# A change to a kernel

A Trainium2 kernel in raw Bass. Each change is traced through the code before it is run; then its result is given, and at the end why.

## The inputs

From the reference program:

~~~python
D_MODEL = 1024
BATCH = 1
SEQ = 512
DEPTH = 2
HEAD_DIM = 64
NSA_HEADS = 4
NSA_KV_HEADS = 1
CMP_LEN = 32
CMP_STRIDE = 16
CMP_HIDDEN = 128
SEL_BLOCK = 64
SEL_TOP = 16
NSA_WINDOW = 512
MLA_HEADS = 4
MLA_Q_RANK = 256
MLA_KV_RANK = 128
MLA_NOPE = 64
MLA_ROPE = 32
MLA_V = 64
ROPE_THETA = 10000.0
SWA_HEADS = 8
SWA_KV_HEADS = 1
SWA_WINDOW = 128
REL_BUCKETS = 32
REL_MAX_DIST = 512
N_BIAS_HEADS = NSA_HEADS + SWA_HEADS
Q_BLOCK = 128
NORM_EPS = 1e-6
NEG = -1e30
BIG = 1e9
W_A = NSA_HEADS * HEAD_DIM
W_B = MLA_HEADS * MLA_V
W_C = SWA_HEADS * HEAD_DIM
D_MIX = W_A + W_B + W_C
A_Q = NSA_HEADS * HEAD_DIM
A_KV = 6 * NSA_KV_HEADS * HEAD_DIM
A_GATE = 3 * NSA_HEADS
B_CQ = MLA_Q_RANK
B_CKV = MLA_KV_RANK
B_KR = MLA_ROPE
C_Q = SWA_HEADS * HEAD_DIM
C_KV = 2 * SWA_KV_HEADS * HEAD_DIM
IN_SIZES = (A_Q, A_KV, A_GATE, B_CQ, B_CKV, B_KR, C_Q, C_KV, D_MIX)
D_IN = A_Q + A_KV + A_GATE + B_CQ + B_CKV + B_KR + C_Q + C_KV + D_MIX
D_MIX_2 = D_MODEL
D_POOL = D_MIX_2 // 2
def setup_inputs(seed=0):
    out = dict(first_inputs(seed))
    for name, value in second_inputs(seed + 1).items():
        if name != "x":
            out[name + "_2"] = value
    return out
def setup_inputs(seed=0):
    import zlib
    import numpy as np
    out = dict(_drawn_inputs(seed))
    spreads = {}
    factors = {'swa_sinks': 4.89, 'pool_scale_2': 8.0, 'hgrn_norm_g_2': 8.0}
    for name, (base, spread) in spreads.items():
        noise = np.random.default_rng([zlib.crc32(name.encode()), seed]).standard_normal(out[name].shape)
        drawn = base * np.exp(spread * noise) if base else spread * noise
        out[name] = __import__('jax').numpy.asarray(drawn.astype(out[name].dtype))
    for name, factor in factors.items():
        out[name] = (out[name] * factor).astype(out[name].dtype)
    return out
~~~

## The kernel

This version passes the check below. Parts that the changes do not touch are left out, as marked.

~~~python
import math
from contextlib import ExitStack
import numpy as np
import concourse.bass as bass
from concourse import mybir
ALU = mybir.AluOpType
ACT = mybir.ActivationFunctionType
AX_X = mybir.AxisListType.X
F32 = mybir.dt.float32
F32R = mybir.dt.float32r
P = 128
T = 512
D = 1024
DC = D // P
NT = T // P
DEPTH = 2
HD = 64
A_HEADS, B_HEADS, C_HEADS = 4, 4, 8
CMP_LEN, CMP_STRIDE = 32, 16
NCMP = T // CMP_STRIDE - 1
ROPE = 32
# ... lines 22 to 27 left out
FF = ((8 * D // 3 + 127) // 128) * 128
FC = FF // P
KH = FC // 2
ALPHA = (2.0 * DEPTH) ** 0.25
HH = 4
POOL_WINDOWS = (2, 4, 8, 16)
PADT = max(POOL_WINDOWS)
(C_QA, C_KSLC, C_KWIN, C_V, C_CMP, C_CQ, C_CKV, C_KR, C_QC, C_KC, C_GATE, C_Z, N_IN) = (
    0, 2, 3, 4, 5, 6, 8, 9, 10, 14, 15, 16, 24)
D_U, D_Q, D_F, D_V, D_G, N_IN2 = 0, 4, 8, 12, 16, 20
S_GPRE, S_GPOST, S_QN, S_KVN, S_SINK, S_PE = 0, 8, 16, 18, 19, 27
S_UQ = S_PE + CMP_LEN
# ... lines 40 to 44 left out
Q_LNG, Q_LNB, Q_PS, Q_HG, Q_LB, Q_FIRST, Q_NOTFIRST, Q_PW = 0, 24, 48, 52, 53, 61, 62, 63
N_S2 = Q_PW + HH * P
# ... lines 47 to 52 left out
RAW_RING = 4
HL_RING = 2
# ... lines 55 to 64 stand in the diff
        self.base, at = {}, 0
        for name, n in phases:
# ... lines 67 to 76 stand in the diff
        sp.dma_start(self.raw[:, u, 0:w], src[bass.ds(layer * self.n[name] + i, 1)].rearrange("o p k -> (o p) k")
                     ).then_inc(self.w_loaded[u], 16)
    def start(self, sp):
        for u in range(RAW_RING):
            self.fetch(sp, self.names[0], 0, u, u)
def load_weights(sp, st, l, name):
    n, base = st.n[name], st.base[name]
    with sp.Fori(1, n // UNROLL) as j:
        for u in range(UNROLL):
            sp.wait_ge(st.w_split, l * st.per_layer + base + j * UNROLL + u + 1)
            st.fetch(sp, name, l, j * UNROLL + u, u)
    after = st.names.index(name) + 1
    nxt, layer = (st.names[after], l) if after < len(st.names) else (st.names[0], l * -1 + (DEPTH - 1))
# ... lines 90 to 133 stand in the diff
        count[0] += 1
        ins.then_inc(sem, 1)
        eng.wait_ge(sem, count[0])
    return link
class Kit:
    def __init__(self, nc, ctx, dram):
        self.nc, self.sem_ctx, self.d = nc, ctx, dram
        self.groups = {}
# ... lines 142 to 149 left out
    def sems(self, tag, names):
        if tag not in self.groups:
            g, nums = {}, []
            for n in names:
                g[n] = self.sem_ctx.enter_context(self.nc.semaphore(f"{tag}_{n}"))
                nums.append(g[n].num)
            runs = []
            for n in sorted(nums):
                if runs and runs[-1].stop == n:
                    runs[-1] = range(runs[-1].start, n + 1)
                else:
                    runs.append(range(n, n + 1))
            self.groups[tag] = (g, runs)
        return self.groups[tag][0]
# ... lines 164 to 173 stand in the diff
    with ExitStack() as ctx:
        def sb(name, shape):
            return ctx.enter_context(nc.sbuf_tensor(name, shape, F32))
# ... lines 177 to 184 left out
        block = ctx.enter_context(nc.Block())
        @block.sync
        def _(sp):
            for dst, src in ((rel, "rel"), (hot, "hot"), (msk, "msk"), (kit.k1, "k1")):
                sp.dma_start(dst[:], d[src]).then_inc(s["loaded"], 16)
            sp.dma_start(kit.x[:], d["x"]).then_inc(s["x_loaded"], 16)
            kit.stream.start(sp)
            sp.wait_ge(s["vec_made"], 2)
            sp.dma_start(d["scratch"], vec[:]).then_inc(s["stored"], 16)
            sp.wait_ge(s["stored"], 16)
            src = d["scratch"]
            sp.dma_start(ha[:], bass.AP(src.tensor, src.offset, [[1, P], [2 * T, A_HEADS], [1, 896]])
                         ).then_inc(s["read_a"], 16)
            sp.dma_start(hc[:], bass.AP(src.tensor, src.offset + A_HEADS * 2 * T + 256,
                                        [[1, P], [2 * T, C_HEADS], [1, 256]])).then_inc(s["read_c"], 16)
# ... lines 200 to 205 stand in the diff
                          ).then_inc(s["vec_mm"], 1)
            ex = kit.k1[:, K_EX:K_EX + P]
            pe.wait_ge(s["read_a"], 16)
            for h in range(A_HEADS):
                pe.matmul(bank[2 + h % 2][:], ex, ha[:, h, 0:T], start=True, stop=True).then_inc(s["turned"], 1)
                for n in range(NT):
                    at = 415 - P * n
                    mm = pe.matmul(bank[4 + h % 2][:, n * 32:n * 32 + NCMP], ex,
# ... lines 214 to 241 left out
                              .rearrange("p (a b) -> p a b", a=2)).then_inc(s["kept"], 1)
# ... lines 243 to 249 stand in the diff
        s = kit.sems("in1", DENSE + ("small", "sq_made", "sq_summed", "ln_made", "rstd_made", "hn_made", "xhi_made",
                                     "xlo_made"))
        block = ctx.enter_context(nc.Block())
        @block.sync
        def _(sp):
            load_weights(sp, st, l, "w_in")
        @block.scalar
        def _(a):
# ... lines 258 to 267 left out
            for c in range(DC):
                a.wait_ge(s["hn_made"], c + 1)
                a.activation(kit.xh[:, c, :], hn[:, c, :], ACT.Copy).then_inc(s["xhi_made"], 1)
# ... lines 271 to 277 stand in the diff
        @block.vector
        def _(v):
            v.wait_ge(s["small"], 32)
            v.wait_ge(s["rstd_made"], 1)
            for c in range(DC):
                v.scalar_tensor_tensor(hn[:, c, :], kit.x[:, c, :], kit.s1[:, S_GPRE + c:S_GPRE + c + 1], rs[:, 1, :],
                                       ALU.mult, ALU.mult).then_inc(s["hn_made"], 1)
                if c >= 1:
                    v.wait_ge(s["xhi_made"], c)
                    v.tensor_tensor(kit.xl[:, c - 1, :], hn[:, c - 1, :], kit.xh[:, c - 1, :].bitcast(F32), ALU.subtract
                                    ).then_inc(s["xlo_made"], 1)
# ... lines 289 to 304 stand in the diff
def phase_prepare(kit):
    nc, bank, proj, s1, k1 = kit.nc, kit.bank, kit.proj, kit.s1, kit.k1
    with ExitStack() as ctx:
        def sb(name, shape):
            return ctx.enter_context(nc.sbuf_tensor(name, shape, F32))
# ... lines 310 to 320 left out
        block = ctx.enter_context(nc.Block())
# ... lines 322 to 461 left out
        def _(g):
            kit.clear(g, "in1")
# ... lines 464 to 490 left out
def phase_attention(kit):
    nc, bank, proj = kit.nc, kit.bank, kit.proj
# ... lines 493 to 506 left out
    with ExitStack() as ctx:
        def sb(name, shape):
            return ctx.enter_context(nc.sbuf_tensor(name, shape, F32))
        lg = sb("lg", [P, L_RING, T])
        pt = sb("pt", [P, PT_RING, T])
# ... lines 512 to 518 left out
        SB, TB, OB, XB = bank[0:2], bank[2:4], bank[4:6], bank[6:8]
        ident = kit.k1[:, K_ID:K_ID + P]
        block = ctx.enter_context(nc.Block())
# ... lines 522 to 603 left out
                    v.tensor_tensor_reduce(lg[:, i % L_RING, 0:u["width"]], SB[i % 2][:, 0:u["width"]], bias(u), -1.0,
                                           start, ALU.add, ALU.min, negm[:, i:i + 1]).then_inc(s["logits"], 1)
# ... lines 606 to 653 left out
        def _(a):
            for i in range(NU + TURN_LAG):
                if i < NU:
# ... lines 657 to 661 left out
                    if u["kind"] == "swa":
                        a.activation(es[:, i:i + 1], kit.s1[:, S_SINK + u["h"]:S_SINK + u["h"] + 1], ACT.Exp,
                                     bias=negm[:, i:i + 1]).then_inc(s["sinks"], 1)
# ... lines 665 to 672 left out
        def _(g):
            kit.clear(g, "prep")
# ... lines 675 to 681 stand in the diff
        s = kit.sems("out1", OUT1_SEMS)
        block = ctx.enter_context(nc.Block())
        mixed = kit.proj[:, C_Z:C_Z + DC, :]
        @block.sync
        def _(sp):
            load_weights(sp, st, l, "w_out")
        @block.scalar
        def _(a):
            for c in range(DC):
                a.activation(kit.xh[:, c, :], mixed[:, c, :], ACT.Copy).then_inc(s["mhi_made"], 1)
# ... lines 692 to 698 stand in the diff
            for c in range(DC):
                if c >= 2:
                    a.wait_ge(s["sq_summed"], c - 1)
# ... lines 702 to 707 left out
        def _(v):
            for c in range(DC):
# ... lines 710 to 716 stand in the diff
                                       ALU.mult, ALU.mult).then_inc(s["scaled"], 1)
            for c in range(DC):
                v.wait_ge(s["scaled"], c + 1)
# ... lines 720 to 728 stand in the diff
                          ).then_inc(s["sq_summed"], 1)
        @block.gpsimd
        def _(g):
            kit.clear(g, "att")
def phase_leave(kit, tags):
    st = kit.stream
    with kit.nc.Block() as block:
        @block.sync
        def _(sp):
            wait_stream_end(sp, st)
    with kit.nc.Block() as block:
        @block.gpsimd
# ... lines 741 to 801 stand in the diff
                    g.tensor_tensor(hm[:, f, :], sg[:, f, :], ub[:, f, :], ALU.mult).then_inc(s["h_made"], 1)
                    g.wait_ge(s["hhi_made"], j * 2 + f + 1)
                    at = bass.ds(j * 2 + f, 1)
                    g.tensor_tensor(hl[:, at, :].rearrange("p o t -> p (o t)"), hm[:, f, :],
                                    hh[:, at, :].rearrange("p o t -> p (o t)").bitcast(F32), ALU.subtract
# ... lines 807 to 827 stand in the diff
        @block.gpsimd
        def _(g):
# ... lines 830 to 897 stand in the diff
            load_weights(sp, st, l, "w_in_2")
# ... lines 899 to 919 stand in the diff
    W = HH * T
    with ExitStack() as ctx:
        def sb(name, shape):
            return ctx.enter_context(nc.sbuf_tensor(name, shape, F32))
        bb = sb("bb", [P, W])
# ... lines 925 to 939 stand in the diff
                             "lev_mm", "acc_made", "at_made", "v_turned", "v_kept", "qe_exp", "qe_made", "kd_made",
# ... lines 941 to 946 left out
        LNLB, LNOM, DIF = 3, 4, 5
# ... lines 948 to 950 left out
        block = ctx.enter_context(nc.Block())
# ... lines 952 to 1094 left out
                v.tensor_tensor(xl_, el_, kl_, ALU.mult).then_inc(s["x_made"], 1)
                v.tensor_tensor(xr_, er_, qr_, ALU.mult).then_inc(s["x_made"], 1)
# ... lines 1097 to 1138 left out
        def _(pe):
# ... lines 1140 to 1187 left out
            for n in range(NT):
                if n >= 1:
                    pe.wait_ge(s["st_made"], 1 if n == 1 else 1 + HH * (n - 1))
                for h in range(HH):
                    out = bank[n][:, h * P:(h + 1) * P]
                    mm = pe.matmul(out, vrow[:, n, h, :], at[:, n, h, :], start=True, stop=n == 0)
                    if n:
                        mm = pe.matmul(out, sta[:, n - 1, h, :], q[:, cols(h, n)], start=False, stop=True)
# ... lines 1196 to 1201 left out
            for c in range(HH):
                if c >= 2:
                    pe.wait_ge(s["hi_made"], c - 1)
                pe.matmul(bank[4 + c % 2][:], kit.s2[:, Q_PW + c * P:Q_PW + (c + 1) * P], p2[:, D_U + c, :],
                          start=True, stop=True).then_inc(s["p_mm"], 1)
# ... lines 1207 to 1214 stand in the diff
                u = p2[:, D_U + i, :]
                link(g.tensor_tensor(pl[:, 0, PADT + 1:], u[:, 1:], u[:, :T - 1], ALU.add))
# ... lines 1217 to 1221 left out
                link(g.tensor_scalar(m[:, PADT:], m[:, PADT:], 1.0 / w, None, ALU.mult))
# ... lines 1223 to 1237 stand in the diff
    with ctx:
        kit = Kit(nc, ctx, dram)
        def sb(c, name, shape, dt=F32):
            return c.enter_context(nc.sbuf_tensor(name, shape, dt))
        kit.bank = [ctx.enter_context(nc.psum_tensor(f"bank{i}", [P, T], F32)) for i in range(8)]
        kit.x = sb(ctx, "x", [P, DC, T])
        kit.xh = sb(ctx, "xh", [P, DC, T], F32R)
        kit.xl = sb(ctx, "xl", [P, DC, T], F32R)
        kit.ones = sb(ctx, "ones", [P, P])
        kit.eps = sb(ctx, "eps", [P, 2])
        with ExitStack() as c1:
# ... lines 1249 to 1257 left out
            kit.sems("out1", OUT1_SEMS)
# ... lines 1259 to 1275 left out
                phase_out1(kit, l)
# ... lines 1277 to 1308 stand in the diff
    r = lambda a, n: np.arange(a, a + n)
    pad = lambda n: np.full(n, -1)
    kv = [r(o[1] + i * HD, HD) for i in range(6)]
    kr = r(o[5], ROPE)
# ... lines 1313 to 1362 left out
def tiles(w, kp=DC):
# ... lines 1364 to 1366 left out
def by_partition(v):
    return v.reshape(v.shape[0], -1, P).transpose(0, 2, 1)
def layouts(i):
    k1, k2, hot, msk, flags = shape_constants()
    L = DEPTH
    w_in = np.concatenate([i["w_in"], np.zeros((L, D, 1), np.float32)], axis=2)[:, :, in_columns()]
# ... lines 1373 to 1376 left out
    s1 = np.concatenate([
        by_partition(i["norm_pre"]), by_partition(i["norm_post"]), by_partition(i["mla_q_norm"]),
        by_partition(i["mla_kv_norm"]), np.broadcast_to(i["swa_sinks"][:, None, :], (L, P, C_HEADS)), pe, uq,
# ... lines 1380 to 1389 stand in the diff
        u = tiles(i[f"ffn{k}_up_2"]).reshape(L, FC, 1, P, DC * P)
        return np.concatenate([g, u], axis=2).reshape(-1, P, DC * P)
# ... lines 1392 to 1394 left out
        "w_in_2": tiles(i["w_in_2"]), "w_out_2": tiles(i["w_out_2"]), "up1": up(1), "up2": up(2),
        "down1": tiles(i["ffn1_down_2"], KH), "down2": tiles(i["ffn2_down_2"], KH),
    }
def program(nc, arrays, stop=None):
    dram = {}
    for name, a in arrays.items():
        dram[name] = nc.dram_tensor(f"in_{name}", a.shape, F32, kind="ExternalInput").ap()
    dram["scratch"] = nc.dram_tensor("bias_by_distance", (A_HEADS + C_HEADS, 2 * T), F32, kind="Internal").ap()
    dram["out"] = nc.dram_tensor("out", (P, DC, T), F32, kind="ExternalOutput").ap()
# ... lines 1404 to 1413 left out
~~~

## The check

Each version is built for the chip and then run in the instruction-level simulator with its race detector on. The run must end, and the outputs must be finite and agree with the reference within bounds. A version can fail by a data race, a semaphore race, a deadlock, NaN or inf, wrong values, a read of memory that it has not written, or a refusal by the build. The simulator fills memory that was never written with NaN and refuses most reads of bytes that still belong to an earlier tile. The race detector takes semaphore waits and drains, with what follows from them, as order. Queue order serves between TensorE's matmuls and transposes, except in the row-tile case below; on another engine it does not order a compute instruction's write after an earlier compute instruction's read, whatever the distance. It also counts as data races, when nothing orders them, two engines on one PSUM bank and 32-partition quadrant, reads included; two matmuls from different row tiles of one tiling mode into one bank and quadrant; and two Pool instructions in which different Q7 cores both read or both write the same 16 partitions, the cores being counted from each operand's start partition. A wait on an engine's compute instruction covers its earlier compute instructions. Most reads of SBUF or PSUM bytes last written under another tensor's name are refused, padding included.

## Change 1, to the kernel above

~~~diff
--- before.py
+++ after.py
@@ -55,10 +55,11 @@
 UNROLL = 4
 class Stream:
     def __init__(self, nc, ctx, tag, phases, dram, width):
-        self.nc = nc
+        self.nc, self.tag, self.width = nc, tag, width
         self.raw = ctx.enter_context(nc.sbuf_tensor(f"{tag}_raw", [P, RAW_RING, width], F32))
         self.w_loaded = [ctx.enter_context(nc.semaphore(f"{tag}_w_loaded{u}")) for u in range(RAW_RING)]
-        self.w_split = ctx.enter_context(nc.semaphore(f"{tag}_w_split"))
+        self.hi_made, self.w_split, self.mm_done = (ctx.enter_context(nc.semaphore(f"{tag}_{x}"))
+                                                    for x in ("hi_made", "w_split", "mm_done"))
         self.dram = dram
         self.n = dict(phases)
         self.names = [name for name, _ in phases]
@@ -67,10 +68,13 @@
             self.base[name] = at
             at += n
         self.per_layer = at
-    def loaded_after(self, l, j):
-        return (l * (self.per_layer // RAW_RING) + j + 1) * 16
+    def allocate_parts(self, ctx, tag=""):
+        self.hi = ctx.enter_context(self.nc.sbuf_tensor(f"{self.tag}{tag}_hi", [P, HL_RING, self.width], F32R))
+        self.lo = ctx.enter_context(self.nc.sbuf_tensor(f"{self.tag}{tag}_lo", [P, HL_RING, self.width], F32R))
     def split_after(self, l, i):
         return l * self.per_layer + i + 1 + RAW_RING
+    def done_after(self, l, i):
+        return l * self.per_layer + i + 1 + HL_RING
     def fetch(self, sp, name, layer, i, u):
         src = self.dram[name]
         w = src.shape[2]
@@ -90,44 +94,60 @@
     for u in range(UNROLL):
         sp.wait_ge(st.w_split, l * st.per_layer + base + n + u + 1)
         st.fetch(sp, nxt, layer, u, u)
-class Parts:
-    def __init__(self, nc, ctx, tag, kp):
-        self.kp = kp
-        self.hi = ctx.enter_context(nc.sbuf_tensor(f"{tag}_hi", [P, HL_RING, kp * P], F32R))
-        self.lo = ctx.enter_context(nc.sbuf_tensor(f"{tag}_lo", [P, HL_RING, kp * P], F32R))
-def split_weights(v, st, pt, sems, l, name, first=0, last=None):
-    hi_made, mm_done = sems["hi_made"], sems["mm_done"]
-    base, w = st.base[name], pt.kp * P
-    last = st.n[name] if last is None else last
-    with v.Fori(first // UNROLL, last // UNROLL) as j:
+def split_tile(v, st, l, i, j, u, w):
+    g, r = l * st.per_layer + i + j * UNROLL + u, (i + u) % RAW_RING
+    h = (i + u) % HL_RING
+    first = (i + u) // RAW_RING * RAW_RING
+    v.wait_ge(st.w_loaded[r], (l * (st.per_layer // RAW_RING) + first // RAW_RING + j + 1) * 16)
+    v.wait_ge(st.mm_done, g + 1)
+    v.tensor_copy(st.hi[:, h, 0:w], st.raw[:, r, 0:w]).then_inc(st.hi_made, 1)
+    v.wait_ge(st.hi_made, g + 1)
+    v.tensor_tensor(st.lo[:, h, 0:w], st.raw[:, r, 0:w], st.hi[:, h, 0:w].bitcast(F32), ALU.subtract
+                    ).then_inc(st.w_split, 1)
+def split_weights(v, st, l, name, first, kp, kp_next):
+    n, at = st.n[name], st.base[name] + first
+    with v.Fori(0, n // UNROLL - 1) as j:
         for u in range(UNROLL):
-            s = u % HL_RING
-            v.wait_ge(st.w_loaded[u], st.loaded_after(l, base // RAW_RING + j))
-            v.wait_ge(mm_done, j * UNROLL + u + 1)
-            v.tensor_copy(pt.hi[:, s, :], st.raw[:, u, 0:w]).then_inc(hi_made, 1)
-            v.wait_ge(hi_made, j * UNROLL + u + 1)
-            v.tensor_tensor(pt.lo[:, s, :], st.raw[:, u, 0:w], pt.hi[:, s, :].bitcast(F32), ALU.subtract
-                            ).then_inc(st.w_split, 1)
-def dense_products(pe, st, pt, sems, l, name, xh, xl, banks, pieces=1, first=0, last=None):
-    mm_done, out_taken = sems["mm_done"], sems["out_taken"]
-    per = UNROLL // pieces
+            split_tile(v, st, l, at, j, u, kp * P)
+    for u in range(UNROLL):
+        split_tile(v, st, l, at + n - UNROLL, 0, u, (kp if u < UNROLL - first else kp_next) * P)
+def three_products(pe, st, out, slot, k, xh, xl, kx, start, stop, low=None):
+    wh = st.hi[:, slot, k * P:(k + 1) * P]
+    wl = st.lo[:, slot, k * P:(k + 1) * P]
+    if low in (None, False):
+        pe.matmul(out[:], wh, xh[:, kx, :], start=start, stop=False)
+        pe.matmul(out[:], wl, xh[:, kx, :], start=False, stop=False)
+    if low in (None, True):
+        return pe.matmul(out[:], wh, xl[:, kx, :], start=False, stop=stop)
+def dense_tile(pe, st, out_taken, l, name, kp, xh, xl, banks, pieces, j, u):
     base = st.base[name]
-    last = st.n[name] if last is None else last
-    with pe.Fori(first // UNROLL, last // UNROLL) as j:
+    out, h = banks[(u // pieces) % len(banks)], u % pieces
+    pe.wait_ge(st.w_split, st.split_after(l, base + j * UNROLL + u))
+    if h == 0:
+        pe.wait_ge(out_taken, j * (UNROLL // pieces) + u // pieces + 1)
+    for k in range(kp):
+        kx = h * kp + k
+        mm = three_products(pe, st, out, u % HL_RING, k, xh, xl, kx, kx == 0, kx == pieces * kp - 1)
+    mm.then_inc(st.mm_done, 1)
+def dense_products(pe, st, out_taken, l, name, kp, xh, xl, banks, pieces=1, first=0):
+    with pe.Fori(first // UNROLL, st.n[name] // UNROLL) as j:
         for u in range(UNROLL):
-            out = banks[(u // pieces) % len(banks)]
-            h = u % pieces
-            pe.wait_ge(st.w_split, st.split_after(l, base + j * UNROLL + u))
-            if h == 0:
-                pe.wait_ge(out_taken, j * per + u // pieces + 1)
-            for k in range(pt.kp):
-                wh = pt.hi[:, u % HL_RING, k * P:(k + 1) * P]
-                wl = pt.lo[:, u % HL_RING, k * P:(k + 1) * P]
-                kx = h * pt.kp + k
-                pe.matmul(out[:], wh, xh[:, kx, :], start=kx == 0, stop=False)
-                pe.matmul(out[:], wh, xl[:, kx, :], start=False, stop=False)
-                mm = pe.matmul(out[:], wl, xh[:, kx, :], start=False, stop=kx == pieces * pt.kp - 1)
-            mm.then_inc(mm_done, 1)
+            dense_tile(pe, st, out_taken, l, name, kp, xh, xl, banks, pieces, j, u)
+def dense_on_arrival(pe, st, s, l, name, kp, xh, xl, banks):
+    base = st.base[name]
+    pe.wait_ge(st.w_split, st.split_after(l, base + 1))
+    pe.wait_ge(s["out_taken"], 2)
+    for k in range(kp):
+        pe.wait_ge(s["xhi_made"], k + 1)
+        for u in range(2):
+            three_products(pe, st, banks[u], u, k, xh, xl, k, k == 0, k == kp - 1, low=False)
+        pe.wait_ge(s["xlo_made"], k + 1)
+        for u in range(2):
+            mm = three_products(pe, st, banks[u], u, k, xh, xl, k, k == 0, k == kp - 1, low=True)
+            if k == kp - 1:
+                mm.then_inc(st.mm_done, 1)
+    for u in range(2, UNROLL):
+        dense_tile(pe, st, s["out_taken"], l, name, kp, xh, xl, banks, 1, 0, u)
 def linker(eng, sem):
     count = [0]
     def link(ins):
@@ -164,10 +184,10 @@
     def clear(self, pool, tag):
         for run in self.groups[tag][1]:
             pool.sem_clear(run)
-DENSE = ("hi_made", "mm_done", "out_taken")
+DENSE = ("out_taken",)
 OUT1_SEMS = DENSE + ("mhi_made", "mlo_made", "sq_made", "sq_summed", "ln_made", "rstd_made", "scaled", "x_made")
-LN_SEMS = DENSE + ("alpha", "r_made", "summed", "mean_made", "cent_made", "sq_made", "sq_summed", "ln_made",
-                   "rstd_made", "norm_made", "x_made", "xhi_made", "xlo_made")
+LN_SEMS = DENSE + ("alpha", "small", "c0_mm", "c0_made", "shifted", "sum_made", "sqsum_made", "sq_made", "sum_mm",
+                   "sqsum_mm", "mean_made", "meansq_made", "var_made", "ln_made", "rstd_made")
 def phase_start(kit):
     nc, d = kit.nc, kit.d
     bank = kit.bank
@@ -200,6 +220,7 @@
             sp.wait_ge(s["x_loaded"], 16)
         @block.tensor
         def _(pe):
+            pe.sem_inc(kit.stream.mm_done, HL_RING)
             pe.wait_ge(s["loaded"], 64)
             for i in range(2):
                 pe.matmul(bank[i][0:A_HEADS + C_HEADS, :], rel[:], hot[:, i * T:(i + 1) * T], start=True, stop=True
@@ -243,7 +264,8 @@
 def phase_project1(kit, l):
     nc, d, bank = kit.nc, kit.d, kit.bank
     with ExitStack() as ctx:
-        st, pt = kit.stream, Parts(nc, ctx, "in1", DC)
+        st = kit.stream
+        st.allocate_parts(ctx, "in")
         hn = kit.proj[:, C_Z:C_Z + DC, :]
         sq = ctx.enter_context(nc.sbuf_tensor("sq1", [P, 2, T], F32))
         rs = ctx.enter_context(nc.sbuf_tensor("rs1", [P, 2, T], F32))
@@ -271,7 +293,7 @@
             a.sem_inc(s["out_taken"], 2)
             with a.Fori(0, N_IN // UNROLL) as j:
                 for u in range(UNROLL):
-                    a.wait_ge(s["mm_done"], j * UNROLL + u + 1 + HL_RING)
+                    a.wait_ge(st.mm_done, st.done_after(l, st.base["w_in"] + j * UNROLL + u))
                     a.activation(kit.proj[:, bass.ds(j * UNROLL + u, 1), :].rearrange("p o t -> p (o t)"), bank[u % 2][:],
                                  ACT.Copy).then_inc(s["out_taken"], 1)
             a.wait_ge(s["small"], 32)
@@ -289,16 +311,15 @@
             v.wait_ge(s["xhi_made"], DC)
             v.tensor_tensor(kit.xl[:, DC - 1, :], hn[:, DC - 1, :], kit.xh[:, DC - 1, :].bitcast(F32), ALU.subtract
                             ).then_inc(s["xlo_made"], 1)
-            split_weights(v, st, pt, s, l, "w_in")
+            split_weights(v, st, l, "w_in", 0, DC, DC)
         @block.tensor
         def _(pe):
             for c in range(DC):
                 pe.wait_ge(s["sq_made"], c + 1)
                 pe.matmul(bank[2][:], kit.ones[:], sq[:, c % 2, :], start=c == 0, stop=c == DC - 1
                           ).then_inc(s["sq_summed"], 1)
-            pe.sem_inc(s["mm_done"], HL_RING)
             pe.wait_ge(s["xlo_made"], DC)
-            dense_products(pe, st, pt, s, l, "w_in", kit.xh, kit.xl, bank[0:2])
+            dense_products(pe, st, s["out_taken"], l, "w_in", DC, kit.xh, kit.xl, bank[0:2])
         @block.gpsimd
         def _(g):
             kit.clear(g, "out1")
@@ -675,7 +696,8 @@
 def phase_out1(kit, l):
     nc, d, bank = kit.nc, kit.d, kit.bank
     with ExitStack() as ctx:
-        st, pt = kit.stream, Parts(nc, ctx, "out1", DC)
+        st = kit.stream
+        st.allocate_parts(ctx, "out")
         y = ctx.enter_context(nc.sbuf_tensor("y1", [P, DC, T], F32))
         sq = ctx.enter_context(nc.sbuf_tensor("sq3", [P, 2, T], F32))
         rs = ctx.enter_context(nc.sbuf_tensor("rs3", [P, 2, T], F32))
@@ -692,7 +714,7 @@
             a.sem_inc(s["out_taken"], 2)
             with a.Fori(0, DC // UNROLL) as j:
                 for u in range(UNROLL):
-                    a.wait_ge(s["mm_done"], j * UNROLL + u + 1 + HL_RING)
+                    a.wait_ge(st.mm_done, st.done_after(l, st.base["w_out"] + j * UNROLL + u))
                     a.activation(y[:, bass.ds(j * UNROLL + u, 1), :].rearrange("p o t -> p (o t)"), bank[u % 2][:],
                                  ACT.Copy).then_inc(s["out_taken"], 1)
             a.wait_ge(s["out_taken"], 2 + DC)
@@ -710,7 +732,7 @@
                 v.wait_ge(s["mhi_made"], c + 1)
                 v.tensor_tensor(kit.xl[:, c, :], mixed[:, c, :], kit.xh[:, c, :].bitcast(F32), ALU.subtract
                                 ).then_inc(s["mlo_made"], 1)
-            split_weights(v, st, pt, s, l, "w_out")
+            split_weights(v, st, l, "w_out", 0, DC, DC)
             v.wait_ge(s["rstd_made"], 1)
             for c in range(DC):
                 v.scalar_tensor_tensor(y[:, c, :], y[:, c, :], kit.s1[:, S_GPOST + c:S_GPOST + c + 1], rs[:, 1, :],
@@ -720,9 +742,8 @@
                 v.tensor_tensor(kit.x[:, c, :], kit.x[:, c, :], y[:, c, :], ALU.add).then_inc(s["x_made"], 1)
         @block.tensor
         def _(pe):
-            pe.sem_inc(s["mm_done"], HL_RING)
             pe.wait_ge(s["mlo_made"], DC)
-            dense_products(pe, st, pt, s, l, "w_out", kit.xh, kit.xl, bank[0:2])
+            dense_products(pe, st, s["out_taken"], l, "w_out", DC, kit.xh, kit.xl, bank[0:2])
             for c in range(DC):
                 pe.wait_ge(s["sq_made"], c + 1)
                 pe.matmul(bank[2][:], kit.ones[:], sq[:, c % 2, :], start=c == 0, stop=c == DC - 1
@@ -741,61 +762,82 @@
         def _(g):
             for tag in tags:
                 kit.clear(g, tag)
-            for sem in st.w_loaded + [st.w_split]:
+            for sem in st.w_loaded + [st.hi_made, st.w_split, st.mm_done]:
                 g.sem_clear(sem)
 def wait_stream_end(sp, st):
     for u in range(RAW_RING):
         sp.wait_ge(st.w_loaded[u], (DEPTH * st.per_layer // RAW_RING + 1) * 16)
-def phase_split_x(kit):
-    nc, d = kit.nc, kit.d
-    s = kit.sems("split", ("hi_made", "lo_made", "loaded"))
+MEAN, RSTD = 0, 1
+def phase_enter2(kit):
+    nc, d, st = kit.nc, kit.d, kit.stream
+    s = kit.sems("enter2", ("loaded", "set"))
     with nc.Block() as block:
         @block.sync
         def _(sp):
+            st.start(sp)
+            sp.dma_start(kit.s2[:], d["s2"][0]).then_inc(s["loaded"], 16)
             sp.dma_start(kit.k2[:], d["k2"]).then_inc(s["loaded"], 16)
-            kit.stream.start(sp)
-            sp.wait_ge(s["loaded"], 16)
-        @block.scalar
-        def _(a):
-            for c in range(DC):
-                a.activation(kit.xh[:, c, :], kit.x[:, c, :], ACT.Copy).then_inc(s["hi_made"], 1)
+            sp.wait_ge(s["loaded"], 32)
+        @block.tensor
+        def _(pe):
+            pe.sem_inc(st.mm_done, HL_RING)
         @block.vector
         def _(v):
-            v.sem_inc(kit.stream.w_split, RAW_RING)
-            for c in range(DC):
-                v.wait_ge(s["hi_made"], c + 1)
-                v.tensor_tensor(kit.xl[:, c, :], kit.x[:, c, :], kit.xh[:, c, :].bitcast(F32), ALU.subtract
-                                ).then_inc(s["lo_made"], 1)
-def phase_ffn_up(kit, l, tag, hh, hl):
+            v.sem_inc(st.w_split, RAW_RING)
+            v.memset(kit.ln[:, MEAN, :], 0.0).then_inc(s["set"], 1)
+            v.memset(kit.ln[:, RSTD, :], 1.0).then_inc(s["set"], 1)
+            for u in range(HL_RING):
+                split_tile(v, st, 0, 0, 0, u, DC * P)
+APPLY_SEMS = ("cent_made", "norm_made", "x_made", "xhi_made", "xlo_made")
+def apply_vector(v, kit, s, which):
+    x, g = kit.x, Q_LNG + which * DC
+    for c in range(DC):
+        v.tensor_tensor(x[:, c, :], x[:, c, :], kit.ln[:, MEAN, :], ALU.subtract).then_inc(s["cent_made"], 1)
+        v.wait_ge(s["cent_made"], c + 1)
+        v.scalar_tensor_tensor(x[:, c, :], x[:, c, :], kit.s2[:, g + c:g + c + 1], kit.ln[:, RSTD, :], ALU.mult, ALU.mult
+                               ).then_inc(s["norm_made"], 1)
+def apply_scalar(a, kit, s, which):
+    x, b = kit.x, Q_LNB + which * DC
+    for c in range(DC):
+        a.wait_ge(s["norm_made"], c + 1)
+        off = kit.s2[:, b + c:b + c + 1]
+        a.activation(kit.xh[:, c, :], x[:, c, :], ACT.Identity, bias=off).then_inc(s["xhi_made"], 1)
+        a.activation(x[:, c, :], x[:, c, :], ACT.Identity, bias=off).then_inc(s["x_made"], 1)
+def apply_gpsimd(g, kit, s):
+    for c in range(DC):
+        g.wait_ge(s["x_made"], c + 1)
+        g.tensor_tensor(kit.xl[:, c, :], kit.x[:, c, :], kit.xh[:, c, :].bitcast(F32), ALU.subtract
+                        ).then_inc(s["xlo_made"], 1)
+def phase_ffn_up(kit, l, tag, hh, hl, which):
     nc, d, bank = kit.nc, kit.d, kit.bank
-    n = 2 * FC
+    n, base = 2 * FC, kit.stream.base[tag]
     with ExitStack() as ctx:
-        st, pt = kit.stream, Parts(nc, ctx, tag, DC)
+        st = kit.stream
         sg = ctx.enter_context(nc.sbuf_tensor(f"{tag}_sg", [P, 2, T], F32))
         ub = ctx.enter_context(nc.sbuf_tensor(f"{tag}_ub", [P, 2, T], F32))
         hm = ctx.enter_context(nc.sbuf_tensor(f"{tag}_hm", [P, 2, T], F32))
-        s = kit.sems("up", DENSE + ("small", "h_made", "hhi_made", "hlo_made"))
+        s = kit.sems("up", DENSE + APPLY_SEMS + ("h_made", "hhi_made", "hlo_made"))
         block = ctx.enter_context(nc.Block())
         @block.sync
         def _(sp):
             load_weights(sp, st, l, tag)
         @block.scalar
         def _(a):
-            a.dma_start(kit.s2[:], d["s2"][bass.ds(l, 1)].rearrange("o p k -> (o p) k")).then_inc(s["small"], 16)
             a.sem_inc(s["out_taken"], 2)
+            apply_scalar(a, kit, s, which)
             with a.Fori(0, n // UNROLL) as j:
                 for f in range(2):
-                    a.wait_ge(s["mm_done"], j * UNROLL + 2 * f + 1 + HL_RING)
+                    a.wait_ge(st.mm_done, st.done_after(l, base + j * UNROLL + 2 * f))
                     a.activation(sg[:, f, :], bank[0][:], ACT.Silu).then_inc(s["out_taken"], 1)
-                    a.wait_ge(s["mm_done"], j * UNROLL + 2 * f + 2 + HL_RING)
+                    a.wait_ge(st.mm_done, st.done_after(l, base + j * UNROLL + 2 * f + 1))
                     a.activation(ub[:, f, :], bank[1][:], ACT.Copy).then_inc(s["out_taken"], 1)
                     a.wait_ge(s["h_made"], j * 2 + f + 1)
                     a.activation(hh[:, bass.ds(j * 2 + f, 1), :].rearrange("p o t -> p (o t)"), hm[:, f, :], ACT.Copy
                                  ).then_inc(s["hhi_made"], 1)
-            a.wait_ge(s["small"], 16)
         @block.gpsimd
         def _(g):
             kit.clear(g, "ln")
+            apply_gpsimd(g, kit, s)
             with g.Fori(0, n // UNROLL) as j:
                 for f in range(2):
                     g.wait_ge(s["out_taken"], j * UNROLL + 2 * f + 4)
@@ -807,21 +849,25 @@
                                     ).then_inc(s["hlo_made"], 1)
         @block.vector
         def _(v):
-            split_weights(v, st, pt, s, l, tag)
+            apply_vector(v, kit, s, which)
+            split_weights(v, st, l, tag, HL_RING, DC, KH)
         @block.tensor
         def _(pe):
-            pe.sem_inc(s["mm_done"], HL_RING)
-            dense_products(pe, st, pt, s, l, tag, kit.xh, kit.xl, bank[0:2])
-def phase_dense_ln(kit, l, tag, cleared, xh, xl, kp, pieces, scale, which):
+            dense_on_arrival(pe, st, s, l, tag, DC, kit.xh, kit.xl, bank[0:2])
+            dense_products(pe, st, s["out_taken"], l, tag, DC, kit.xh, kit.xl, bank[0:2], first=UNROLL)
+def phase_dense_ln(kit, l, tag, cleared, xh, xl, kp, kp_next, pieces, scale, next_small=False):
     nc, d, bank, x = kit.nc, kit.d, kit.bank, kit.x
-    n = DC * pieces
-    per = UNROLL // pieces
+    n, base = DC * pieces, kit.stream.base[tag]
+    last = DC - 1
     with ExitStack() as ctx:
-        st, pt = kit.stream, Parts(nc, ctx, tag, kp)
-        yt = ctx.enter_context(nc.sbuf_tensor(f"{tag}_yt", [P, 2, T], F32))
-        rs = ctx.enter_context(nc.sbuf_tensor(f"{tag}_rs", [P, 2, T], F32))
+        st = kit.stream
+        sq = ctx.enter_context(nc.sbuf_tensor(f"{tag}_sq", [P, 2, T], F32))
+        acc = ctx.enter_context(nc.sbuf_tensor(f"{tag}_acc", [P, 2, T], F32))
+        c0 = ctx.enter_context(nc.sbuf_tensor(f"{tag}_c0", [P, T], F32))
         s = kit.sems("ln", LN_SEMS)
         block = ctx.enter_context(nc.Block())
+        def shifted(c):
+            return (2, 1)[c] if c < 2 else c + 1
         @block.sync
         def _(sp):
             load_weights(sp, st, l, tag)
@@ -830,68 +876,90 @@
             kit.clear(g, cleared)
             for c in range(DC):
                 g.tensor_scalar(x[:, c, :], x[:, c, :], ALPHA, None, ALU.mult).then_inc(s["alpha"], 1)
-            g.sem_inc(s["r_made"], 2)
+            def shift(c):
+                g.tensor_tensor(x[:, c, :], x[:, c, :], c0[:], ALU.subtract).then_inc(s["shifted"], 1)
             g.wait_ge(s["alpha"], DC)
-            with g.Fori(0, DC // per) as j:
-                for u in range(per):
-                    g.wait_ge(s["out_taken"], j * per + u + 3)
-                    xc = x[:, bass.ds(j * per + u, 1), :].rearrange("p o t -> p (o t)")
-                    g.tensor_tensor(xc, xc, yt[:, u % 2, :], ALU.add).then_inc(s["r_made"], 1)
+            g.wait_ge(s["c0_made"], 1)
+            shift(1)
+            shift(0)
+            for c in range(1, last):
+                shift(c + 1)
+                g.wait_ge(s["out_taken"], c + 3)
+                g.wait_ge(s["shifted"], max(2, shifted(c)))
+                if c > 1:
+                    g.wait_ge(s["sum_made"], c - 1)
+                g.tensor_tensor(acc[:, 0, :], x[:, 0, :] if c == 1 else acc[:, 0, :], x[:, c, :], ALU.add
+                                ).then_inc(s["sum_made"], 1)
+                g.wait_ge(s["sq_made"], c + 1)
+                if c > 1:
+                    g.wait_ge(s["sqsum_made"], c - 1)
+                g.tensor_tensor(acc[:, 1, :], sq[:, 0, :] if c == 1 else acc[:, 1, :], sq[:, c % 2, :], ALU.add
+                                ).then_inc(s["sqsum_made"], 1)
         @block.scalar
         def _(a):
-            a.sem_inc(s["out_taken"], 2)
-            with a.Fori(0, DC // per) as j:
-                for u in range(per):
-                    a.wait_ge(s["mm_done"], j * UNROLL + (u + 1) * pieces + HL_RING)
-                    a.wait_ge(s["r_made"], j * per + u + 1)
-                    a.activation(yt[:, u % 2, :], bank[u % 2][:], ACT.Copy, scale=scale).then_inc(s["out_taken"], 1)
-            a.wait_ge(s["summed"], 1)
-            a.activation(rs[:, 0, :], bank[2][:], ACT.Copy, scale=1.0 / D).then_inc(s["mean_made"], 1)
+            if next_small:
+                a.dma_start(kit.s2[:], d["s2"][bass.ds(l + 1, 1)].rearrange("o p k -> (o p) k")).then_inc(s["small"], 16)
+            a.wait_ge(s["c0_mm"], 1)
+            a.activation(c0[:], bank[2][:], ACT.Copy, scale=1.0 / P).then_inc(s["c0_made"], 1)
             for c in range(DC):
-                a.wait_ge(s["cent_made"], c + 1)
+                if c == 0:
+                    a.wait_ge(s["shifted"], shifted(0))
+                else:
+                    a.wait_ge(s["out_taken"], c + 3)
                 if c >= 2:
-                    a.wait_ge(s["sq_summed"], c - 1)
-                a.activation(yt[:, c % 2, :], x[:, c, :], ACT.Square).then_inc(s["sq_made"], 1)
-            a.wait_ge(s["sq_summed"], DC)
-            a.activation(rs[:, 0, :], bank[3][:], ACT.Ln, bias=kit.eps[:, 1:2], scale=1.0 / D).then_inc(s["ln_made"], 1)
+                    a.wait_ge(s["sqsum_made"], max(1, c - 2))
+                a.activation(sq[:, c % 2, :], x[:, c, :], ACT.Square).then_inc(s["sq_made"], 1)
+            a.wait_ge(s["sum_mm"], 1)
+            a.activation(c0[:], bank[2][:], ACT.Square, scale=1.0 / D).then_inc(s["meansq_made"], 1)
+            a.activation(kit.ln[:, MEAN, :], bank[2][:], ACT.Copy, scale=1.0 / D).then_inc(s["mean_made"], 1)
+            a.wait_ge(s["var_made"], 1)
+            a.activation(c0[:], c0[:], ACT.Ln, bias=kit.eps[:, 1:2]).then_inc(s["ln_made"], 1)
             a.wait_ge(s["ln_made"], 1)
-            a.activation(rs[:, 1, :], rs[:, 0, :], ACT.Exp, scale=-0.5).then_inc(s["rstd_made"], 1)
-            for c in range(DC):
-                b = kit.s2[:, Q_LNB + which * DC + c:Q_LNB + which * DC + c + 1]
-                a.wait_ge(s["norm_made"], c + 1)
-                a.activation(kit.xh[:, c, :], x[:, c, :], ACT.Identity, bias=b).then_inc(s["xhi_made"], 1)
-                a.activation(x[:, c, :], x[:, c, :], ACT.Identity, bias=b).then_inc(s["x_made"], 1)
+            a.activation(kit.ln[:, RSTD, :], c0[:], ACT.Exp, scale=-0.5).then_inc(s["rstd_made"], 1)
+            if next_small:
+                a.wait_ge(s["small"], 16)
         @block.vector
         def _(v):
-            split_weights(v, st, pt, s, l, tag)
-            v.wait_ge(s["mean_made"], 1)
-            for c in range(DC):
-                v.tensor_tensor(x[:, c, :], x[:, c, :], rs[:, 0, :], ALU.subtract).then_inc(s["cent_made"], 1)
-            v.wait_ge(s["rstd_made"], 1)
-            for c in range(DC):
-                v.scalar_tensor_tensor(x[:, c, :], x[:, c, :], kit.s2[:, Q_LNG + which * DC + c:Q_LNG + which * DC + c + 1],
-                                       rs[:, 1, :], ALU.mult, ALU.mult).then_inc(s["norm_made"], 1)
-            for c in range(DC):
-                v.wait_ge(s["x_made"], c + 1)
-                v.tensor_tensor(kit.xl[:, c, :], x[:, c, :], kit.xh[:, c, :].bitcast(F32), ALU.subtract
-                                ).then_inc(s["xlo_made"], 1)
+            def split(i):
+                split_tile(v, st, l, base, 0, i, (kp if i < n else kp_next) * P)
+            for i in range(n):
+                if i < n - 1:
+                    split(i + HL_RING)
+                if i % pieces == pieces - 1:
+                    c = i // pieces
+                    v.wait_ge(st.mm_done, st.done_after(l, base + i))
+                    if c == 0:
+                        v.wait_ge(s["alpha"], 1)
+                    else:
+                        v.wait_ge(s["shifted"], shifted(c))
+                    v.scalar_tensor_tensor(x[:, c, :], bank[c % 2][:], scale, x[:, c, :], ALU.mult, ALU.add
+                                           ).then_inc(s["out_taken"], 1)
+            split(n + HL_RING - 1)
+            v.wait_ge(s["sqsum_mm"], 1)
+            v.wait_ge(s["meansq_made"], 1)
+            v.scalar_tensor_tensor(c0[:], bank[3][:], 1.0 / D, c0[:], ALU.mult, ALU.subtract).then_inc(s["var_made"], 1)
         @block.tensor
         def _(pe):
-            pe.sem_inc(s["mm_done"], HL_RING)
-            dense_products(pe, st, pt, s, l, tag, xh, xl, bank[0:2], pieces)
-            for c in range(DC):
-                pe.wait_ge(s["r_made"], c + 3)
-                mm = pe.matmul(bank[2][:], kit.ones[:], x[:, c, :], start=c == 0, stop=c == DC - 1)
-            mm.then_inc(s["summed"], 1)
-            for c in range(DC):
-                pe.wait_ge(s["sq_made"], c + 1)
-                pe.matmul(bank[3][:], kit.ones[:], yt[:, c % 2, :], start=c == 0, stop=c == DC - 1
-                          ).then_inc(s["sq_summed"], 1)
+            pe.sem_inc(s["out_taken"], 2)
+            for u in range(UNROLL):
+                dense_tile(pe, st, s["out_taken"], l, tag, kp, xh, xl, bank[0:2], pieces, 0, u)
+                if u == pieces:
+                    pe.wait_ge(s["out_taken"], 3)
+                    pe.matmul(bank[2][:], kit.ones[:], x[:, 0, :], start=True, stop=True).then_inc(s["c0_mm"], 1)
+            dense_products(pe, st, s["out_taken"], l, tag, kp, xh, xl, bank[0:2], pieces, first=UNROLL)
+            pe.wait_ge(s["sum_made"], last - 1)
+            pe.matmul(bank[2][:], kit.ones[:], acc[:, 0, :], start=True, stop=False)
+            pe.wait_ge(s["sqsum_made"], last - 1)
+            pe.matmul(bank[3][:], kit.ones[:], acc[:, 1, :], start=True, stop=False)
+            pe.wait_ge(s["out_taken"], DC + 2)
+            pe.matmul(bank[2][:], kit.ones[:], x[:, last, :], start=False, stop=True).then_inc(s["sum_mm"], 1)
+            pe.wait_ge(s["sq_made"], DC)
+            pe.matmul(bank[3][:], kit.ones[:], sq[:, last % 2, :], start=False, stop=True).then_inc(s["sqsum_mm"], 1)
 def phase_project2(kit, l, p2):
     nc, d, bank = kit.nc, kit.d, kit.bank
     with ExitStack() as ctx:
-        st, pt = kit.stream, Parts(nc, ctx, "in2", DC)
-        s = kit.sems("in2", DENSE)
+        st = kit.stream
+        s = kit.sems("in2", DENSE + APPLY_SEMS)
         block = ctx.enter_context(nc.Block())
         @block.sync
         def _(sp):
@@ -899,21 +967,24 @@
         @block.scalar
         def _(a):
             a.sem_inc(s["out_taken"], 2)
+            apply_scalar(a, kit, s, 1)
             with a.Fori(0, N_IN2 // UNROLL) as j:
                 for u in range(UNROLL):
-                    a.wait_ge(s["mm_done"], j * UNROLL + u + 1 + HL_RING)
+                    a.wait_ge(st.mm_done, st.done_after(l, st.base["w_in_2"] + j * UNROLL + u))
                     a.activation(p2[:, bass.ds(j * UNROLL + u, 1), :].rearrange("p o t -> p (o t)"), bank[u % 2][:],
                                  ACT.Copy).then_inc(s["out_taken"], 1)
         @block.vector
         def _(v):
-            split_weights(v, st, pt, s, l, "w_in_2")
+            apply_vector(v, kit, s, 1)
+            split_weights(v, st, l, "w_in_2", HL_RING, DC, DC)
         @block.tensor
         def _(pe):
-            pe.sem_inc(s["mm_done"], HL_RING)
-            dense_products(pe, st, pt, s, l, "w_in_2", kit.xh, kit.xl, bank[0:2])
+            dense_on_arrival(pe, st, s, l, "w_in_2", DC, kit.xh, kit.xl, bank[0:2])
+            dense_products(pe, st, s["out_taken"], l, "w_in_2", DC, kit.xh, kit.xl, bank[0:2], first=UNROLL)
         @block.gpsimd
         def _(g):
             kit.clear(g, "ln")
+            apply_gpsimd(g, kit, s)
 LEVELS = (64, 32, 16, 8, 4, 2, 1)
 def phase_mixers(kit, p2):
     nc, bank = kit.nc, kit.bank
@@ -925,15 +996,14 @@
         kk = sb("kk", [P, W])
         df = sb("df", [P, 2, W])
         xx = sb("xx", [P, 2, W])
-        kr = sb("kr", [P, NT, HH, P])
+        kr = p2[:, D_F:D_F + HH, :].rearrange("p n (h c) -> p n h c", h=HH)
         vrow = sb("vrow", [P, NT, HH, P])
-        at = sb("at", [P, NT, HH, P])
-        ad = sb("ad", [P, NT * HH, 32])
-        tm = sb("tm", [P, NT * HH, 32])
+        at = p2[:, D_V:D_V + HH, :].rearrange("p n (h t) -> p n h t", h=HH)
+        pl = p2[:, D_V:D_V + HH, :].rearrange("p n t -> p (n t)")[:, 0:2 * (PADT + T)].rearrange("p (s t) -> p s t", s=2)
+        ad, tm = (kit.ln[:, i, :].rearrange("p (a t) -> p a t", t=32) for i in range(2))
         sta = sb("sta", [P, 3, HH, P])
         el = sb("el", [P, NT * HH])
         lbv = sb("lbv", [P, 6, HH])
-        pl = sb("pl", [P, 2, PADT + T])
         ident = kit.k2[:, 0:P]
         s = kit.sems("mix", ("chain_v", "abs_f", "exp_f", "ln_f", "ls_made", "km_made", "k_made", "a_made", "m_made", "lb_in",
                              "lb_act", "lb_made", "e2", "e3", "e4", "b_made", "sub_made", "exp_made", "x_made", "top_mm",
@@ -1207,8 +1277,7 @@
         @block.gpsimd
         def _(g):
             kit.clear(g, "in2")
-            g.memset(at[:, 0:2, :, :], 0.0).then_inc(s["zeroed"], 1)
-            g.memset(at[:, 2:4, :, :], 0.0).then_inc(s["zeroed"], 1)
+            g.wait_ge(s["v_turned"], NT)
             link = linker(g, s["pool_chain"])
             link(g.memset(pl[:, :, 0:PADT], 0.0))
             for i, w in enumerate(POOL_WINDOWS):
@@ -1223,15 +1292,34 @@
                 link(g.tensor_tensor(m[:, :PADT], m[:, :PADT], kit.k2[:, M_INV + i * PADT:M_INV + (i + 1) * PADT], ALU.mult))
                 g.tensor_tensor(u, m, u, ALU.subtract).then_inc(s["pooled"], 1)
                 g.wait_ge(s["pooled"], i + 1)
-def phase_store(kit, stream=None):
+            g.memset(at[:, 0:2, :, :], 0.0).then_inc(s["zeroed"], 1)
+            g.memset(at[:, 2:4, :, :], 0.0).then_inc(s["zeroed"], 1)
+def phase_store(kit):
     nc, d = kit.nc, kit.d
-    s = kit.sems("store", ("stored",))
+    s = kit.sems("store", APPLY_SEMS + ("stored",))
     with nc.Block() as block:
+        @block.vector
+        def _(v):
+            apply_vector(v, kit, s, 0)
+        @block.scalar
+        def _(a):
+            for c in range(DC):
+                a.wait_ge(s["norm_made"], c + 1)
+                a.activation(kit.x[:, c, :], kit.x[:, c, :], ACT.Identity, bias=kit.s2[:, Q_LNB + c:Q_LNB + c + 1]
+                             ).then_inc(s["x_made"], 1)
         @block.sync
         def _(sp):
-            sp.dma_start(d["out"], kit.x[:]).then_inc(s["stored"], 16)
-            if stream:
-                wait_stream_end(sp, stream)
+            for c in range(0, DC, 2):
+                sp.wait_ge(s["x_made"], c + 2)
+                sp.dma_start(d["out"][:, c:c + 2, :], kit.x[:, c:c + 2, :]).then_inc(s["stored"], 16)
+            wait_stream_end(sp, kit.stream)
+            sp.wait_ge(s["stored"], 16 * DC // 2)
+def phase_store_plain(kit):
+    s = kit.sems("store", ("stored",))
+    with kit.nc.Block() as block:
+        @block.sync
+        def _(sp):
+            sp.dma_start(kit.d["out"], kit.x[:]).then_inc(s["stored"], 16)
             sp.wait_ge(s["stored"], 16)
 def hybrid_kernel(nc, dram, stop=None):
     ctx = ExitStack()
@@ -1277,32 +1365,34 @@
             phase_leave(kit, ("start", "out1"))
         kit.sem_ctx = ctx
         if stop == "block1":
-            phase_store(kit)
+            phase_store_plain(kit)
             return
         with ExitStack() as c1:
             kit.stream = Stream(nc, c1, "two", (("up1", 2 * FC), ("down1", 2 * DC), ("w_in_2", N_IN2), ("w_out_2", DC),
                                                 ("up2", 2 * FC), ("down2", 2 * DC)), dram, KH * P)
             kit.k2 = sb(c1, "k2", [P, N_K2])
             kit.s2 = sb(c1, "s2", [P, N_S2])
-            phase_split_x(kit)
+            kit.ln = sb(c1, "ln", [P, 2, T])
+            kit.stream.allocate_parts(c1)
+            phase_enter2(kit)
             kit.sems("ln", LN_SEMS)
             with nc.Fori(0, DEPTH) as l:
                 with ExitStack() as c2:
                     hh = sb(c2, "hh1", [P, FC, T], F32R)
                     hl = sb(c2, "hl1", [P, FC, T], F32R)
-                    phase_ffn_up(kit, l, "up1", hh, hl)
-                    phase_dense_ln(kit, l, "down1", "up", hh, hl, KH, 2, 0.5, 0)
+                    phase_ffn_up(kit, l, "up1", hh, hl, 0)
+                    phase_dense_ln(kit, l, "down1", "up", hh, hl, KH, DC, 2, 0.5)
                 with ExitStack() as c2:
                     p2 = sb(c2, "p2", [P, N_IN2, T])
                     phase_project2(kit, l, p2)
                     phase_mixers(kit, p2)
-                phase_dense_ln(kit, l, "w_out_2", "mix", kit.xh, kit.xl, DC, 1, 1.0, 1)
+                phase_dense_ln(kit, l, "w_out_2", "mix", kit.xh, kit.xl, DC, DC, 1, 1.0)
                 with ExitStack() as c2:
                     hh = sb(c2, "hh2", [P, FC, T], F32R)
                     hl = sb(c2, "hl2", [P, FC, T], F32R)
-                    phase_ffn_up(kit, l, "up2", hh, hl)
-                    phase_dense_ln(kit, l, "down2", "up", hh, hl, KH, 2, 0.5, 2)
-        phase_store(kit, kit.stream)
+                    phase_ffn_up(kit, l, "up2", hh, hl, 2)
+                    phase_dense_ln(kit, l, "down2", "up", hh, hl, KH, DC, 2, 0.5, next_small=True)
+        phase_store(kit)
 def in_columns():
     sizes = (A_HEADS * HD, 6 * HD, 3 * A_HEADS, 256, 128, ROPE, C_HEADS * HD, 2 * HD, D)
     o = np.concatenate([[0], np.cumsum(sizes)])
@@ -1380,10 +1470,18 @@
         ukv[:, :, :, 0].reshape(L, P, -1), ukv[:, :, :, 1].reshape(L, P, -1), w2[:, 0], w2[:, 0], w2[:, 1], w2[:, 1]], axis=2)
     w1 = i["cmp_w1"].reshape(L, 2, CMP_LEN, HD, P).transpose(0, 1, 3, 2, 4).reshape(L, P, CMP_LEN * P)
     lb = by_partition(i["lb_param_2"]).transpose(1, 0, 2).reshape(1, P, -1)
+    def ln_sets(v, neutral):
+        first = np.full((1, D), neutral, np.float32)
+        return np.concatenate([by_partition(np.concatenate([first, v[:-1, 2]])), by_partition(v[:, 0]),
+                               by_partition(v[:, 1])], axis=2)
     s2 = np.concatenate([
-        by_partition(i["ln_g_2"].reshape(L, -1)), by_partition(i["ln_b_2"].reshape(L, -1)),
+        ln_sets(i["ln_g_2"], 1), ln_sets(i["ln_b_2"], 0),
         by_partition(i["pool_scale_2"]), by_partition(i["hgrn_norm_g_2"]), np.broadcast_to(lb, (L, P, 2 * HH)), flags,
         i["pool_w_2"].transpose(0, 2, 1, 3).reshape(L, P, -1)], axis=2)
+    end = np.zeros((1, P, N_S2), np.float32)
+    end[0, :, Q_LNG:Q_LNG + DC] = by_partition(i["ln_g_2"][-1:, 2])[0]
+    end[0, :, Q_LNB:Q_LNB + DC] = by_partition(i["ln_b_2"][-1:, 2])[0]
+    s2 = np.concatenate([s2, end])
     assert s1.shape[2] == N_S1 and s2.shape[2] == N_S2
     def up(k):
         g = tiles(i[f"ffn{k}_gate_2"]).reshape(L, FC, 1, P, DC * P)
~~~

### Trace

1. Hunks in order:
- Stream: `hi_made`, `w_split`, `mm_done` become stream semaphores; `allocate_parts` holds `hi`/`lo`; `done_after` is added.
- `split_tile`, `split_weights`, `three_products`, `dense_tile`, `dense_products`, `dense_on_arrival` replace the old helpers.
- Groups DENSE and LN_SEMS change; `phase_start` seeds `mm_done` with 2.
- project1 and out1 use global counts.
- `phase_leave` clears three more semaphores.
- `phase_enter2` replaces the x split; the `apply_*` helpers normalise at the consumer.
- `phase_ffn_up`, `phase_project2`: apply, then products on arrival.
- `phase_dense_ln`: new statistics with `sq`, `acc`, `c0`, banks 0-3.
- mixers: `kr`, `at`, `pl` become views of `p2`; `ad`, `tm` of `kit.ln`; the zeroing moves after pooling.
- store: a normalisation is added; hybrid allocates `ln` and parts in c1.
- layouts: `s2` gains a third row set and shifted LN columns.

2. Tile counts. FC = 22, KH = 11. Stream two has per_layer 44+16+20+8+44+16 = 148, with bases 0, 44, 60, 80, 88, 132, all multiples of 4. Splitting tile g waits `mm_done >= g+1`; with the seed of 2 that means tiles 0..g-2 are finished, exactly the earlier owner of slot g%2. PE waits `w_split >= g+1+4`, with seed 4. `done_after` is g+1+2. All three agree.

3. Does split-ahead break ranges? For up1, `at` = 2: the Fori takes tiles 2..41, the tail 42..45. In the tail, u<2 uses kp = 8 and u = 2,3 uses KH = 11, matching down1. The `w_loaded` wait for tile 4 (u=2, j=0) has `first` = 4, hence 2*16, the second fetch of slot 0. In down1, `split(i+2)` for i = 0..14 covers 2..16 and the last call covers 17. At the end of l = 1 the two extra tiles come from the refetch (`layer` = 0), and `wait_stream_end` wants (74+1)*16. Counts fit.

4. Can split-ahead deadlock with SP? Fetching next-phase slot u needs `w_split` for tile n-4+u, which comes before tile n+u in the split order, so SP always leads.

5. `phase_enter2`: w_split gets 4, then tiles 0 and 1 wait `mm_done` 1 and 2, met by `pe.sem_inc(st.mm_done, HL_RING)`. MEAN is 0 and RSTD 1, `s2` row 0 has gain 1, bias 0: the first apply leaves x unchanged.

6. Apply. V subtracts, waits `cent_made`, scales; ACT waits `norm_made`, writes xh, then x in place; Pool waits `x_made`, which covers the earlier xh write. PE waits `xhi_made` and then `xlo_made` per chunk. ACT writes x after its own read of x for xh: this exact pair stood in the old `phase_dense_ln`, which the detector accepted; no new shape of access arises there.

7. `dense_on_arrival`: tiles 0 and 1 fill banks 0 and 1; start at k = 0's first product, stop at k = 7's low product. Nothing else starts a group in those banks. `mm_done` rises twice, ACT drains, then tile 2 waits `out_taken` 3. V enters its splits after apply and needs tile 0 only through `mm_done`. No cycle.

8. `phase_dense_ln`, c = 0: V waits `alpha` 1 and `mm_done`, adds into x[0], out_taken = 3. PE then forms bank 2 from x[0]; ACT makes `c0`; Pool shifts x[1], then x[0]. `shifted` gives 2 for c=0, 1 for c=1, 3 for c=2, 8 for c=7; the issue order 1,0,2..7 agrees. For chunks 1 to 7 the shift precedes the add, so every chunk loses c0 exactly once.

9. Is `out_taken` raised by two engines a semaphore race? PE adds 2 before its matmuls; V adds only after `mm_done` from those matmuls. Ordered.

10. `sq` ring: c = 2 waits `sqsum_made` 1, whose addition read sq[0] and sq[1]; c = 3 also waits 1; c = 7 waits 5, whose step read sq[1] for c=5. Pool's `acc` steps number 6 each; PE waits 6, then adds chunk 7 directly. All eight chunks are counted.

11. Reuse of `c0`: Square into it follows `sum_mm`, which follows out_taken 10, which follows `shifted` 8, so all readers finished. V's variance waits `sqsum_mm` and `meansq_made` and takes one PSUM input. Ln and Exp wait in turn. ACT reads bank 2 while V reads bank 3: distinct banks.

12. LN columns: set 0 is the previous layer's third norm, which=1 is `v[:, 0]`, which=2 is `v[:, 1]`. Row 2 (`l + 1` = 2) exists through `end`. `small` is awaited before that block closes. Group clears: ln is cleared in up and in2, up in the down phases, in2 in mixers, mix in w_out_2.

13. Mixer views: `pl` needs 1056 of 2048 elements. Pool waits `v_turned` >= NT before touching D_V; whether that count is the whole of V's transposes, and whether PE turns V before anything that needs `zeroed`, lies in left-out lines, as does the last read of D_F before `kr`. `at` is zeroed after the wait on `pooled`, so pl's readers are done. The names stay `p2` and `kit.ln`; kit.ln's last reader was project2, and w_out_2 rewrites it.

14. Space, mixers, bytes: x/xh/xl 49152, raw 22528, hi/lo 22528, ln 4096, s2 2300, ones and eps 520, p2 40960, bb/kk 16384, df/xx 32768, vrow 8192, sta 6144, el/lbv 160: 205732 plus k2. By the Trainium skill's SBUF page about 208 KiB is usable, leaving about 7,100 for k2, whose width is not printed. The earlier form took 203812, so growth is 1920. The FFN phase comes to 203524 plus k2. Undecided by printed lines, no overflow shown.

15. `phase_store` runs outside c1, after the stream's semaphores and `s2`/`ln` are released. No tensor is allocated afterwards, so the bytes persist under their names. Could the six new store semaphores take the stream's numbers, with stale counts? The previous store likewise allocated `stored` there and then waited on the released `w_loaded`; an alias would already have mixed store increments with in-flight fetch increments. That points away from reuse, though the allocator is not visible.

16. Weighing: no printed line yields a fault. The riskiest new access is the `pl` write over D_V, closed by `g.wait_ge(s["v_turned"], NT)` as far as printed; semaphore allocation in the store and the k2 width remain residual doubts. The forecast is a pass.

Verdict before the run: it passes the check (chance of passing: 71 in 100).

### Result

The version passed the check.

## Why change 1 passed

A near version failed with a data race:

~~~text
RaceCondition: Single-core race (core 0)
READ(x) without proper synchronization with prior op WRITE(x) which is Pool instruction #68, but this READ is only synchronized with Pool instructions through #67.
Prior Instruction I-5221 :  PL TensorTensor out=[dt.float32@x_set:[[4096, 128], [1, 512]]] in=[dt.float32@x_set:[[4096, 128], [1, 512]], dt.float32@down1_c0_set:[[512, 128], [1, 512]]] op=AluOpType.subtract  update:S[ln_shifted]++1
Current Instruction I-5225 :  PL TensorTensor wait:S[ln_shifted]>=1 out=[dt.float32@down1_acc_set:[[1024, 128], [1, 512]]] in=[dt.float32@x_set:[[4096, 128], [1, 512]], dt.float32@x_set+512:[[4096, 128], [1, 512]]] op=AluOpType.add  update:S[ln_sum_made]++1
~~~

From that version to this one:

~~~diff
--- before.py
+++ after.py
@@ -886,5 +886,5 @@
                 shift(c + 1)
                 g.wait_ge(s["out_taken"], c + 3)
-                g.wait_ge(s["shifted"], shifted(c))
+                g.wait_ge(s["shifted"], max(2, shifted(c)))
                 if c > 1:
                     g.wait_ge(s["sum_made"], c - 1)
~~~

The tightest place is Pool's first sum in `phase_dense_ln`. Pool issues `shift(1)` and then `shift(0)`, so `shifted` reaches 1 when x[1] is moved and 2 when x[0] is. The add for c = 1 reads both: `x[:, 0, :] if c == 1 else acc[:, 0, :]` and x[1]. Its wait is `max(2, shifted(c))`, which is 2 and covers both writes.

The near version waited for `shifted(c)`, which is 1. Its message shows exactly that: I-5221 subtracts `c0` in place in x[0]; I-5225, waiting `S[ln_shifted]>=1`, reads x[0] and `x_set+512`, which is x[1]. Nothing else orders the pair: `out_taken` 4 follows V's add for chunk 1, which itself waits only `shifted` 1, and `sq_made` is awaited after this add. For c of 2 or more `shifted(c)` is at least 3, so the maximum changes only c = 1.

The rule comes from the message and the check's description: the detector does not take Pool's own queue order for this read after a write; a wait or an explicit drain must cover it. The Trainium skill's GPSIMD page says consecutive Pool instructions are no barrier between different Q7 cores. Both operands here start at partition 0, so each core rereads its own partitions, a case that page does not call stale; not run on a chip.

The trace in hindsight. The forecast was right, but the deciding read was never tested. Step 8 gives the values "2 for c=0, 1 for c=1" and checks them only against Pool's issue order and V's adds. Step 10 counts Pool's `acc` steps without saying that the first also reads x[0], so `max(2, shifted(c))` goes unquoted, and step 16 names the `pl` write as the riskiest instead.

Step 15 is false in "six new store semaphores": APPLY_SEMS adds five, and `stored` was already there. Step 1 is false in "clears three more semaphores": `phase_leave` already cleared `w_split`, so it gains two, `hi_made` and `mm_done`; and `w_split` does not "become" a stream semaphore, since it was one before the change.

Steps 13 and 14 rested on left-out lines (the `v_turned` count, D_F's last reader, the width of k2), and step 15 on an unseen allocator. The pass settles these for the build and the simulator.

To carry over. When a change issues in-place updates out of index order and counts them on one semaphore, check each reader of several chunks, on the same Pool queue too, against the highest count among its operands.
